# A change to a kernel

A Trainium2 kernel in raw Bass. Each change is traced through the code before it is run; then its result is given, and at the end why.

## The inputs

From the reference program:

~~~python
D_MODEL = 1024
BATCH = 1
SEQ = 256
DEPTH = 2
CTX_LEN = 256
GRID_W = 64
N_BRANCH = 3
BRANCH_W = D_MODEL // 2
RET_HEADS = 4
RET_DK = BRANCH_W // RET_HEADS
DIFF_HEADS = 4
DIFF_DV = BRANCH_W // DIFF_HEADS
DIFF_DQK = DIFF_DV // 2
MLP_GROUPS = 4
MLP_GW = BRANCH_W // MLP_GROUPS
CHUNK = 128
RET_CHUNK = 128
Q_BLOCK = 128
ROPE_BASE = 10000.0
EPS = 1e-6
KV_SIZES = (BRANCH_W, BRANCH_W, BRANCH_W, BRANCH_W)
REST_SIZES = (BRANCH_W,) * 7 + (N_BRANCH * D_MODEL,)
IN_SIZES = KV_SIZES + REST_SIZES
KV_COLS = 4 * BRANCH_W
IN_COLS = KV_COLS + 7 * BRANCH_W + N_BRANCH * D_MODEL
HEAD_DIM = 64
SB_HEADS = 8
FOX_HEADS = 8
DSA_HEADS = 8
DSA_KV_HEADS = 2
DSA_GROUP = DSA_HEADS // DSA_KV_HEADS
IDX_HEADS = 4
IDX_DIM = 64
BRANCH_WIDTH = SB_HEADS * HEAD_DIM
D_FF = 4 * D_MODEL
ROPE_THETA = 500000.0
ROT_DIM = HEAD_DIM // 4
TOPK_MAX = 256
NORM_EPS = 1e-6
COL_TOTAL = sum(COL_SIZES)
COL_SPLITS = tuple(sum(COL_SIZES[:i + 1]) for i in range(len(COL_SIZES) - 1))
def setup_inputs(seed=0):
    out = dict(first_inputs(seed))
    for name, value in second_inputs(seed + 1).items():
        if name != "x":
            out[name + "_2"] = value
    return out
def setup_inputs(seed=0):
    import zlib
    import numpy as np
    out = dict(_drawn_inputs(seed))
    spreads = {}
    factors = {'diff_lambda_k': 4.013, 'g_mix_2': 2.68, 'g_final_2': 2.712}
    for name, (base, spread) in spreads.items():
        noise = np.random.default_rng([zlib.crc32(name.encode()), seed]).standard_normal(out[name].shape)
        drawn = base * np.exp(spread * noise) if base else spread * noise
        out[name] = jnp.asarray(drawn.astype(out[name].dtype))
    for name, factor in factors.items():
        out[name] = (out[name] * factor).astype(out[name].dtype)
    return out
~~~

## The kernel

This version passes the check below. Parts that the changes do not touch are left out, as marked.

~~~python
import math
from contextlib import ExitStack, contextmanager
import numpy as np
import concourse.bass as bass
from concourse import mybir
F32, F32R, BF16, I32 = mybir.dt.float32, mybir.dt.float32r, mybir.dt.bfloat16, mybir.dt.int32
ACT, ALU, AX = mybir.ActivationFunctionType, mybir.AluOpType, mybir.AxisListType
P = 128
D = 1024
S = 256
TT = S // P
KT = D // P
CH = 512
SLAB_K = 2
MODZ, MODW, MODN = 8, 3, 256
SLOTS = 4
DEPTH = 2
# ... lines 18 to 37 left out
    def __call__(self, sem, n=1):
# ... lines 39 to 53 left out
def constants():
    p = np.arange(P)
    tok = np.arange(S, dtype=np.float32)
    rows, cols = (np.arange(S) // 64).astype(np.float32), (np.arange(S) % 64).astype(np.float32)
# ... lines 58 to 61 left out
        both = np.stack([np.cos(ang), np.sin(ang)], axis=1).astype(np.float32)
# ... lines 63 to 73 left out
    parts = dict(
        ident=np.eye(P, dtype=np.float32), pick=pick.reshape(P, -1), rope_r=angles(DK1), rope_d=angles(DH), reach=reach,
# ... lines 76 to 100 left out
def build(nc, g, out):
# ... lines 102 to 111 left out
    with ExitStack() as ctx:
        def sem(name):
            return ctx.enter_context(nc.semaphore(name))
        raw = sb("raw", [P, SLOTS, SLAB_K, CH])
        whi = sb("whi", [P, SLOTS, SLAB_K, CH], F32R)
        wlo = sb("wlo", [P, SLOTS, SLAB_K, CH], F32R)
# ... lines 118 to 131 left out
        hhi, hlo = hparts[:, 0], hparts[:, 1]
# ... lines 133 to 140 left out
        h_pairs = [[buf[:, 2 * q:2 * q + 2] for q in range(KT // 2)] for buf in (hhi, hlo)]
# ... lines 142 to 152 left out
        normed = sb_at("normed", [P, TT, D], F32, place["o"] + D * 4)
# ... lines 154 to 174 left out
        modT = sb("modT", [P, 2, KT, 2])
# ... lines 176 to 180 left out
        ident, later, every, upto = cst["ident"], cst["later"], cst["every"], cst["upto"]
# ... lines 182 to 218 left out
        gate2 = [sb_at(f"gate2_{n}", [P, TT, CH], F32, at) for n, at in enumerate((
# ... lines 220 to 230 left out
        g_banks = ctx.enter_context(nc.psum_tensor("G", [P, 4, CH], F32))
        a_banks = ctx.enter_context(nc.psum_tensor("A", [P, 4, CH], F32))
        G = [g_banks[:, i] for i in range(4)]
        A = [a_banks[:, i] for i in range(4)]
        HB = [A[2], A[3], G[2], G[3]]
        HB_EDGE = [A[2], A[3], A[2], A[3]]
        HB_FIRST = [A[0], A[1], A[3], A[2]]
        HB_OUT = [A[0], A[1], A[2], A[3]]
        PAIR = [a_banks[:, 0:2], g_banks[:, 2:4]]
# ... lines 240 to 256 left out
        gate_copied, squared = sem("gate_copied"), sem("squared")
        raw_full = [sem(f"raw_full{i}") for i in range(SLOTS)]
        hi_ready, lo_ready, weights_used = sem("hi_ready"), sem("lo_ready"), sem("weights_used")
        eps_set = sem("eps_set")
        act_step, dve_step = sem("act_step"), sem("dve_step")
        silu_c = sem("silu_c")
        lg_exp, lg_ready, lam_dot, lam_exp = sem("lg_exp"), sem("lg_ready"), sem("lam_dot"), sem("lam_exp")
        ang_ready, sin_ready = sem("ang_ready"), sem("sin_ready")
# ... lines 265 to 270 stand in the diff
            "rms_ready", "norm_ready", "h_turned", "h_high", "h_split"))
        rstd_ready = sem("rstd_ready")
        tile_turned = sem("tile_turned")
        ss_ready, x_updated, x_closed = sem("ss_ready"), sem("x_updated"), sem("x_closed")
        var_ready, dev_ready, topk_step = sem("var_ready"), sem("dev_ready"), sem("topk_step")
        rope_in, rope_done = sem("rope_in"), sem("rope_done")
        roped, turned, turned_copied = sem("roped"), sem("turned"), sem("turned_copied")
# ... lines 278 to 299 left out
        PASSES = [(False, 0, True), (True, 0, True), (False, 1, False), (True, 1, True)]
        N_CONST, N_STAGE, N_TABLE = 1, 2, (2, 3)
        N_FIRST = sizes["ident"] + sizes["pick"]
        LAYER_SLABS = 15 * SLOTS + 12 + 8 + 8 * 8
        slabs = 3 * (17 * SLOTS + 12 + 8) + 4 * SLOTS + DEPTH * LAYER_SLABS
        assert slabs % SLOTS == 0
# ... lines 306 to 325 left out
        def _(sp):
            w = Tally(sp)
            def slab(mat, row, col, slot, n=CH):
                sp.wait_ge(lo_ready, w(lo_ready))
                src = mat[bass.ds(row, SLAB_K * P), bass.ds(col, n)].rearrange("(k p) n -> p k n", p=P)
                sp.dma_start(raw[:, slot, :, 0:n], src).then_inc(raw_full[slot], 16)
# ... lines 332 to 338 left out
            def mod_slab():
# ... lines 340 to 345 left out
                src = flat["w_mod"][l * D + q * SLAB_K * P:l * D + (q + 1) * SLAB_K * P, c * CH:(c + 1) * CH]
                src = src.rearrange("(k p) n -> p k n", p=P)
                if i < 4 * SLOTS:
                    if i >= MODZ:
                        sp.wait_ge(mod_used, w(mod_used))
                    sp.dma_start(modz[:, i % MODZ], src).then_inc(modz_full[i % MODZ], 16)
                else:
                    if i >= 4 * SLOTS + MODW:
                        sp.wait_ge(modw_used, w(modw_used))
                    sp.dma_start(modw[:, i % MODW], src).then_inc(modw_full[i % MODW], 16)
# ... lines 356 to 363 left out
            def merge(wb, wo, row_b, row_o):
                for u in range(6):
                    for s in range(2):
                        slab(wb, row_b + (u % 3) * W + s * SLAB_K * P, (u // 3) * CH, 2 * (u % 2) + s)
                for s0 in (0, 2):
                    for n in range(D // CH):
                        for s in range(2):
                            slab(wo, row_o + (s0 + s) * SLAB_K * P, n * CH, 2 * n + s)
            for n, (is_x, l, full) in enumerate(PASSES):
                if full:
                    if n == 0:
                        first_chunks()
                    for c, col in enumerate([RK, RQ, DKc, DQ, RV, DV] + LATE):
                        if n == 0 and c < 3:
                            continue
                        for s in range(SLOTS):
                            slab(flat["w_in"], l * D + s * SLAB_K * P, col, s)
# ... lines 381 to 384 left out
                else:
                    with w.loop(4, {lo_ready.name: SLOTS}) as i:
# ... lines 387 to 389 left out
            for l in range(DEPTH):
# ... lines 391 to 394 left out
                with w.loop(6, {lo_ready.name: SLOTS}) as i:
                    chunk(flat["w_in_2"], l * D, i * CH + GL)
                merge(flat["w_branch_2"], flat["w_out_2"], l * 3 * W, l * D)
                def down(row):
                    for n in range(D // CH):
                        for s in range(2):
                            slab(flat["w_down_2"], row + s * SLAB_K * P, n * CH, 2 * n + s)
                chunk(flat["w_up_2"], l * D, 0)
                with w.loop(FF // CH - 1, {lo_ready.name: 2 * SLOTS}) as i:
# ... lines 404 to 406 left out
            for t in range(TT):
                for c in range(D // CH):
                    cols = slice(c * CH, (c + 1) * CH)
                    if c == 0:
                        sp.wait_ge(out_scaled, w(out_scaled))
                    else:
                        sp.wait_ge(out_ready, w(out_ready))
                    sp.dma_start(out[0][t * P:(t + 1) * P, cols], x[:, t, cols]).then_inc(out_stored, 16)
            sp.wait_ge(out_stored, w(out_stored, 16 * TT * (D // CH)))
        @block.gpsimd
# ... lines 417 to 431 stand in the diff
                low_chunks(LAYER_SLABS // SLOTS - 2 - (1 if l == DEPTH - 1 else 0))
        @block.scalar
        def _(act):
            w = Tally(act)
            def link(ins):
                ins.then_inc(act_step, 1)
                act.wait_ge(act_step, w(act_step))
            def split(slot, n=CH):
                act.wait_ge(raw_full[slot], w(raw_full[slot], 16))
                act.activation(whi[:, slot, :, 0:n], raw[:, slot, :, 0:n], ACT.Copy).then_inc(hi_ready, 1)
            def split_chunk_but_last(n=CH, beside=None):
                for s in range(SLOTS - 1):
                    act.wait_ge(weights_used, w(weights_used))
                    split(s, n)
                    if beside is not None:
                        beside(s)
            def evacuate(p, dst, func, scale=None, n=CH, beside=None):
# ... lines 449 to 453 left out
                split(SLOTS - 1, n)
                if beside is not None:
                    beside(SLOTS - 1)
            def pass_by(p):
                split_chunk_but_last()
                act.wait_ge(rope_in, w(rope_in, TT))
                split(SLOTS - 1)
            def late_slab(n, dst, banks, scale=None, func=ACT.Copy):
                c, s = divmod(n, SLOTS)
                if s < SLOTS - 1:
                    act.wait_ge(weights_used, w(weights_used))
                else:
                    for t in range(TT):
                        act.wait_ge(late_projected, w(late_projected))
                        act.activation(dst[c][t], banks[t][:], func, scale=1.0 if scale is None else scale[t])\
                           .then_inc(late_evacuated, 1)
                split(s)
            def pair_counts(n_chunks):
                d = {weights_used.name: 3 * n_chunks, projected.name: TT * n_chunks}
                return d | {raw_full[s].name: 16 * n_chunks for s in range(SLOTS)}
            def columns(dst, c):
                return [dst[:, t, bass.ds(c, CH)] for t in range(TT)]
            def norm(src):
                for t in range(TT):
                    ins = act.activation(junk[:], src[:, t], ACT.Square, accum_out=ss[:, t:t + 1])
                    link(ins)
                act.activation(rms[:, 0:TT], ss[:, 0:TT], ACT.Sqrt, bias=eps[:], scale=1.0 / D).then_inc(rms_ready, 1)
            def turned_high(scale, shift, banks=HB, quarters=range(4), high=h_pairs[0]):
                for q in quarters:
                    act.wait_ge(h_turned, w(h_turned))
# ... lines 484 to 489 left out
                    ins.then_inc(h_high, 1)
# ... lines 491 to 494 left out
            def copy_turned(dsts, scales):
                for n, (dst, scale) in enumerate(zip(dsts, scales)):
                    act.wait_ge(turned, w(turned))
                    act.activation(dst, A[n % 4][:, 0:dst.shape[-1]], ACT.Copy, scale=scale).then_inc(turned_copied, 1)
            def split_high(dsts, bank=0):
                for n, dst in enumerate(dsts, bank):
                    act.wait_ge(split_turned, w(split_turned))
                    act.activation(dst, A[n % 4][:], ACT.Copy).then_inc(split_hi, 1)
            def two_kt(buf, n=KT):
                return [buf[:, 2 * q:2 * q + 2, :].rearrange("p k s -> p (k s)") for q in range(n // 2)]
            def square_sum(src, t, n):
                part = ss[:, 2 * n + t:2 * n + t + 1]
                act.activation(junk[:, n * CH:(n + 1) * CH], src, ACT.Square, accum_out=part).then_inc(squared, 1)
# ... lines 508 to 513 left out
            def branch(u):
                act.wait_ge(weights_used, w(weights_used))
# ... lines 516 to 518 left out
            def close_by_column(ready, edge):
                for n in range(D // CH):
                    act.wait_ge(weights_used, w(weights_used))
# ... lines 522 to 526 left out
            def merge(more, in_first, final=False, beside=None, first=0, edge=None):
                for u in range(first, 6):
                    branch(u)
                    if u == 4:
                        split_high(two_kt(hhi)[0:2])
                    if beside is not None:
                        beside(u)
                for s in range(SLOTS):
                    if s == 2:
                        split_high(two_kt(hhi)[2:4], 2)
                    act.wait_ge(weights_used, w(weights_used))
                    split(s)
                if final:
                    for c in range(D // CH):
                        act.wait_ge(gate_spread, w(gate_spread))
                        act.activation(gate_row[:, c * CH:(c + 1) * CH], A[c][:], ACT.Copy).then_inc(gate_copied, 1)
                    act.activation(rms[:, 15:16], eps[:], ACT.Sqrt)
                if final:
                    for t in range(TT):
                        for n in range(D // CH):
                            if t == TT - 1:
                                act.wait_ge(weights_used, w(weights_used))
                                split(2 * n)
                            act.wait_ge(out_projected, w(out_projected))
                            square_sum(G[2 * n + t][:], t, n)
                            if t == TT - 1:
                                split(2 * n + 1)
# ... lines 554 to 558 left out
                for n in range(D // CH):
                    act.wait_ge(weights_used, w(weights_used))
                    split(2 * n)
                    for t in range(TT):
                        act.wait_ge(projected, w(projected))
                        act.activation(oproj[:, t, n * CH:(n + 1) * CH], G[2 * n + t][:], ACT.Copy).then_inc(out_evacuated, 1)
                    split(2 * n + 1)
# ... lines 566 to 573 left out
                for part in dist_parts[l]:
                    n = part.shape[1] * TT * S
                    act.dma_start(part[:].rearrange("p a n -> p (a n)"), g["k_dist"][:, at:at + n]).then_inc(tables_in, 16)
                    at += n
                act.dma_start(wsT[:], g["mlp_w_s"][l].rearrange("a j i -> j a i")).then_inc(tables_in, 16)
            def mod_copy():
                act.wait_ge(mod_used, w(mod_used, 2 * SLOTS))
# ... lines 581 to 587 stand in the diff
                    split(1 + q)
                split(3)
                for slot in range(2):
                    act.wait_ge(weights_used, w(weights_used))
                    split(slot)
                mod_copy()
                for slot in range(2, 4):
                    act.wait_ge(weights_used, w(weights_used))
                    split(slot)
# ... lines 597 to 602 left out
                for slot in range(2):
                    act.wait_ge(weights_used, w(weights_used))
                    split(slot)
                for c, col in enumerate((RK, RQ, DKc)):
                    act.wait_ge(weights_used, w(weights_used))
                    split((2 * c + 2) % SLOTS)
                    for t in range(TT):
                        act.wait_ge(projected, w(projected))
                        act.activation(z[:, t, col:col + W], (G[0:2], G[2:4], A[0:2])[c][t][:], ACT.Copy).then_inc(evacuated, 1)
                    split((2 * c + 3) % SLOTS)
            for n, (is_x, l, full) in enumerate(PASSES):
# ... lines 614 to 633 left out
                elif n == 2:
                    evacuate(0, columns(z, RK), ACT.Copy)
# ... lines 636 to 643 left out
                def copy_heads(g):
                    act.wait_ge(turned, w(turned))
                    dst, scale = heads_dst[g]
                    act.activation(dst.rearrange("p h s -> p (h s)"), A[g % 2][:], ACT.Copy, scale=scale).then_inc(turned_copied, 1)
# ... lines 648 to 716 left out
                for h in range(H1):
# ... lines 718 to 729 left out
                    for i in range(TT):
                        act.wait_ge(diff_turned, w(diff_turned))
                        act.activation(aT[:, i, 0:nk], A[2 * i][:, 0:nk], ACT.Copy).then_inc(diff_aT, 1)
                    late_slab(late, late_dst, G[2:4])
                    late += 1
                    for t in range(TT):
                        act.wait_ge(diff_out, w(diff_out))
                        act.activation(o[:, 2, t, h * P:(h + 1) * P], G[t][:, 0:P], ACT.Copy).then_inc(diff_read, 1)
# ... lines 738 to 796 left out
            def layer(l):
# ... lines 798 to 800 left out
                if l == 0:
                    for q in range(4):
                        act.wait_ge(h_turned, w(h_turned))
# ... lines 804 to 806 left out
                        ins.then_inc(h_high, 1)
# ... lines 808 to 835 left out
                def copy_weights(j):
                    act.wait_ge(sm_turned, w(sm_turned))
                    act.activation(tmp[:, j % 2, 1], PAIR[j % 2][:, :, 0:3 * P], ACT.Copy).then_inc(sm_copied, 1)
# ... lines 839 to 846 left out
                def outputs_high(j):
                    grp, q = divmod(j // 2, 2)
                    act.wait_ge(heads_out, w(heads_out))
                    act.activation(two_kt(ohi[:, grp], 4)[q], OUT[q][:], ACT.Copy).then_inc(split_hi, 1)
                late = LATE_FIRST
                for i in range(PAIRS + 2):
                    if i < PAIRS:
                        own = tmp[:, i % 2]
# ... lines 855 to 857 left out
                        act.activation(own[:, 1], own[:, 0], ACT.Ln, bias=one[:]).then_inc(sb_log, 1)
# ... lines 859 to 906 left out
                def squared_high(j):
                    for n in range(2):
                        act.wait_ge(ff_sq, w(ff_sq))
                        act.activation(squares_hi[j % 2][:, 2 * n:2 * n + 2], squares_of(j, n), ACT.Copy).then_inc(split_hi, 1)
                def step(j):
                    for s in range(SLOTS - 1):
                        act.wait_ge(weights_used, w(weights_used))
# ... lines 914 to 919 left out
                    else:
                        for n, pair in enumerate(UP_PAIRS):
                            act.wait_ge(up_done, w(up_done))
                            act.activation(frelu[:, n].rearrange("p (b s) -> p b s", b=2), pair[:, :, S:2 * S], ACT.Copy)                               .then_inc(up_copied, 1)
                        split(SLOTS - 1)
                        relu_sum()
                    for s in range(SLOTS):
                        act.wait_ge(weights_used, w(weights_used))
# ... lines 928 to 932 left out
                split(SLOTS - 1)
                step(0)
                per = {weights_used.name: 14, up_done.name: 4, up_summed.name: 4, ff_sq.name: 4}
                per |= {raw_full[s].name: 64 for s in range(SLOTS)}
# ... lines 937 to 939 left out
                if l < DEPTH - 1:
# ... lines 941 to 943 left out
                for t in range(TT):
                    for n in range(D // CH):
                        if t == TT - 1:
                            act.wait_ge(weights_used, w(weights_used))
# ... lines 948 to 951 left out
                    act.activation(x[:, t, 0:CH], frelu[:, t], ACT.Copy, scale=rstd[:, t:t + 1]).then_inc(out_scaled, 1)
            for l in range(DEPTH):
                layer(l)
        @block.vector
        def _(dve):
            w = Tally(dve)
            def link(ins):
                ins.then_inc(dve_step, 1)
                dve.wait_ge(dve_step, w(dve_step))
            def norm(src):
                dve.wait_ge(rms_ready, w(rms_ready))
                link(dve.reciprocal(rstd[:, 0:TT], rms[:, 0:TT]))
                for t in range(TT):
                    dve.tensor_scalar(normed[:, t], src[:, t], rstd[:, t:t + 1], None, ALU.mult).then_inc(norm_ready, 1)
            def stream_low(n, quarters):
                a = 0 if PASSES[n][0] else 1
                turned_low(lambda k: modT[:, 1, k, a:a + 1], lambda k: modT[:, 0, k, a:a + 1], HB_FIRST if n == 0 else HB_EDGE,
                           quarters, h_ctx_pairs if n == 2 else h_pairs)
            def turned_low(scale, shift, banks=HB, quarters=range(4), pairs=h_pairs):
                for q in quarters:
                    high, low = pairs[0][q], pairs[1][q]
                    dve.wait_ge(h_high, w(h_high))
                    parts = [(k, banks[q][:, (k % 2) * S:(k % 2 + 1) * S]) for k in range(2 * q, 2 * q + 2)]
                    if shift is not None:
                        for k, part in parts:
                            ins = dve.tensor_scalar(part, part, scale(k), shift(k), ALU.mult, ALU.add)
                        link(ins)
                        both = banks[q].rearrange("p (k s) -> p k s", k=2)
                        ins = dve.tensor_tensor(low, both, high.bitcast(F32), ALU.subtract)
                    else:
                        for k, part in parts:
# ... lines 983 to 988 stand in the diff
            mods = {"n": 0}
            def mod_accs(c):
                return [(a, A[2 + a], modacc[:, a]) for a in range(2)] if c < 6 else [(0, A[c - 4], modacc[:, c - 6])]
            def mod_slab():
                i = mods["n"]
                mods["n"] += 1
                c, q = divmod(i, SLOTS)
                slot = (4 * SLOTS + i) % MODW
                dve.wait_ge(modw_full[slot], w(modw_full[slot], 16))
                for kk in range(SLAB_K):
                    k = q * SLAB_K + kk
                    part = modw[:, slot, kk]
                    for a, bank, kept in mod_accs(c):
# ... lines 1002 to 1004 left out
                        else:
                            ins = dve.scalar_tensor_tensor(kept if k == KT - 1 else bank[:], part, row, bank[:], ALU.mult, ALU.add)
                    if kk < SLAB_K - 1:
# ... lines 1008 to 1013 left out
            def sum_rows(c):
                dve.wait_ge(rows_turned, w(rows_turned))
                for a, bank, _ in mod_accs(c):
                    ins = dve.tensor_reduce(modsum[:, c, :, a], bank[:].rearrange("p (j k) -> p j k", k=P), AX.X, ALU.add)
                ins.then_inc(rows_summed, 1)
                dve.wait_ge(rows_summed, w(rows_summed))
            def gate_rows(c, l):
                link(dve.tensor_tensor(modG[:, l], mod_rows(c, 2), bmodT[:, l, 2 * KT:].unsqueeze(2).to_broadcast([P, KT, 2]), ALU.add))
                return dve.tensor_tensor(modG[:, l], modG[:, l], gpostT[:, l].unsqueeze(2).to_broadcast([P, KT, 2]), ALU.mult)
            def first_shift_scale(half):
                ks = slice(half * KT // 2, (half + 1) * KT // 2)
# ... lines 1025 to 1027 left out
                link(dve.tensor_tensor(modT[:, :, ks], rows, bias, ALU.add))
                dve.scalar_tensor_tensor(modT[:, 1, ks], modT[:, 1, ks], 1.0, gpreT[:, 0, ks].unsqueeze(2).to_broadcast([P, KT // 2, 2]),
                                         ALU.add, ALU.mult).then_inc(modT_ready, 1)
# ... lines 1031 to 1033 left out
            def shift_scale(rows, l):
                link(dve.tensor_tensor(modT[:].rearrange("p c k a -> p (c k) a"), rows,
                                       bmodT[:, l, 0:2 * KT].unsqueeze(2).to_broadcast([P, 2 * KT, 2]), ALU.add))
                return dve.scalar_tensor_tensor(modT[:, 1], modT[:, 1], 1.0, gpreT[:, l].unsqueeze(2).to_broadcast([P, KT, 2]),
                                                ALU.add, ALU.mult)
            def first_tile(l, b):
                dve.wait_ge(tile_turned, w(tile_turned))
                for q in range(2 * b, 2 * b + 2):
# ... lines 1042 to 1047 left out
                    ins.then_inc(h_split, 1)
            def second_tile_low(l):
                for q in range(4):
                    dve.wait_ge(h_high, w(h_high))
# ... lines 1052 to 1054 left out
                    ins.then_inc(h_split, 1)
# ... lines 1056 to 1090 left out
            def split_low(dst_hi, dst_lo, banks=A):
                for n, (hi, lo) in enumerate(zip(dst_hi, dst_lo)):
                    dve.wait_ge(split_hi, w(split_hi))
                    dve.tensor_tensor(lo, banks[n % len(banks)][:], hi.bitcast(F32), ALU.subtract).then_inc(split_lo, 1)
# ... lines 1095 to 1104 left out
            def merge(gate, part, then_norm=None, direct=(), split=True, edge=None):
# ... lines 1106 to 1108 left out
                for u in range(6):
# ... lines 1110 to 1114 left out
                    for t in range(TT):
# ... lines 1116 to 1119 left out
                        else:
                            link(dve.tensor_tensor(bank[:], bank[:], gate(2 * b + n, t), ALU.mult))
                            dve.tensor_tensor(part(t, n), part(t, n), bank[:], ALU.add).then_inc(merged, 1)
# ... lines 1123 to 1132 left out
            def decay_rates():
# ... lines 1134 to 1137 left out
                link(dve.tensor_scalar(den, u, 2.0, None, ALU.add))
# ... lines 1139 to 1142 left out
                for n in range(17, 1, -2):
                    link(dve.scalar_tensor_tensor(acc, acc, 2.0 / n, t2_, ALU.add, ALU.mult))
                link(dve.scalar_tensor_tensor(acc, acc, 2.0, t1, ALU.add, ALU.mult))
                link(dve.tensor_scalar(t1, lgt[:, 0], 0.0, None, ALU.min))
                dve.tensor_tensor(lg[:].rearrange("p l d h -> p (l d h)"), t1, acc, ALU.subtract).then_inc(lg_ready, 1)
            def other_constants():
# ... lines 1149 to 1152 left out
                dve.tensor_reduce(lam[:], dq, AX.X, ALU.add).then_inc(lam_dot, 1)
            def lambdas():
                dve.wait_ge(lam_exp, w(lam_exp))
                for l in range(DEPTH):
                    start = 0.8 - 0.6 * math.exp(-0.3 * l)
                    link(dve.tensor_tensor(nlam[:, l:l + 1], lam[:, 2 * l + 1:2 * l + 2], lam[:, 2 * l:2 * l + 1], ALU.subtract))
                    link(dve.tensor_scalar(nlam[:, l:l + 1], nlam[:, l:l + 1], -start, None, ALU.add))
            def angles():
# ... lines 1161 to 1166 left out
                link(dve.tensor_scalar(ang[:, 3], ang[:, 1], 1.0 / (2 * math.pi), big, ALU.mult, ALU.add))
                link(dve.tensor_scalar(ang[:, 3], ang[:, 3], big, None, ALU.subtract))
                turn = [6.28125, 0.00193500518798828125, 2 * math.pi - 6.28125 - 0.00193500518798828125]
                src = ang[:, 1]
                for c in turn:
                    link(dve.scalar_tensor_tensor(ang[:, 2], ang[:, 3], -c, src, ALU.mult, ALU.add))
                    src = ang[:, 2]
                link(dve.tensor_scalar(ang[:, 2], ang[:, 2], math.pi, -math.pi, ALU.min, ALU.max))
                link(dve.scalar_tensor_tensor(ang[:, 3], ang[:, 2], -1.0, ang[:, 2], ALU.mult, ALU.max))
                dve.tensor_scalar(ang[:, 3], ang[:, 3], -1.0, math.pi / 2, ALU.mult, ALU.add).then_inc(ang_ready, 1)
            dve.wait_ge(ctx_in, w(ctx_in, 16))
            norm(cx)
            dve.wait_ge(params_in, w(params_in, 16))
            decay_rates()
            dve.memset(modsum[:], 0.0).then_inc(dve_step, 1)
            dve.wait_ge(dve_step, w(dve_step))
            for n, (is_x, l, full) in enumerate(PASSES):
# ... lines 1184 to 1190 stand in the diff
                        both = A[1 - h % 2][:] if l == 0 else e[:, h % 2, 0]
                        link(dve.tensor_tensor(both, both, e[:, h % 2, 1], ALU.mult))
                        dve.tensor_tensor(decay[:, h], both, dists[l][2], ALU.mult).then_inc(decay_built, 1)
                if n > 0:
                    stream_low(n, (None, (2, 3), (2, 3), (3,))[n])
                if n == 0:
                    dve.wait_ge(h_split, SLOTS)
# ... lines 1198 to 1222 left out
                if n == 2:
# ... lines 1224 to 1229 left out
                    stream_low(3, (0, 1, 2))
# ... lines 1231 to 1244 left out
                if is_x:
                    for c, (col, heads, table) in enumerate(((RK, H1, rope_r), (RQ, H1, rope_r), (DKc, 2 * H1, rope_d),
                                                             (DQ, 2 * H1, rope_d))):
                        v = z[:, :, col:col + W].rearrange("p t (h c n) -> p t h c n", h=heads, c=2)
                        for t in range(TT):
# ... lines 1250 to 1258 left out
                            dve.tensor_tensor(v[:, t, :, 1], x2, s1, ALU.add).then_inc(rope_done, 1)
# ... lines 1260 to 1284 left out
                for i in range(H1 + 1):
# ... lines 1286 to 1295 left out
                    if i >= 1:
# ... lines 1297 to 1313 left out
                        if is_x:
                            part = e[:, h % 2, 1, 0:TT * P].rearrange("p (t n) -> p t n", t=TT)
                            dve.tensor_tensor(res, inner, part, ALU.add).then_inc(ret_read, 1)
# ... lines 1317 to 1326 left out
                def mix(i):
# ... lines 1328 to 1331 left out
                    dve.scalar_tensor_tensor(e[:, i % 2, 0, 0:nk], e[:, i % 2, 1, 0:nk], rsum[:, i % 2, 1:2], e[:, i % 2, 0, 0:nk],
                                             ALU.mult, ALU.add).then_inc(diff_mixed, 1)
# ... lines 1334 to 1393 left out
            def layer(l):
# ... lines 1395 to 1437 left out
                dve.tensor_tensor(work[:, 0:P], work[:, 0:P], causal16, ALU.add).then_inc(idx_summed, 1)
# ... lines 1439 to 1461 left out
                dve.tensor_tensor(negc[2 * PART:], negr[2 * PART:], negm[2 * PART:], ALU.subtract).then_inc(cum_copied, 1)
# ... lines 1463 to 1487 left out
                for i in range(PAIRS + 2):
                    bank, own = PAIR[i % 2], tmp[:, i % 2]
                    if i < PAIRS:
# ... lines 1491 to 1494 left out
                        dve.tensor_tensor(parts[:, 0], own[:, 0], parts[:, 1].bitcast(F32), ALU.subtract).then_inc(sb_soft, 1)
# ... lines 1496 to 1531 left out
                def up_sums():
                    for n, total in enumerate(UP_SUM):
                        dve.wait_ge(up_copied, w(up_copied))
                        dve.tensor_tensor(total, total, frelu[:, n].rearrange("p (b s) -> p b s", b=2), ALU.add).then_inc(up_summed, 1)
# ... lines 1536 to 1540 left out
                def squared_low(j):
                    for n in range(2):
                        dve.wait_ge(split_hi, w(split_hi))
                        dve.tensor_tensor(squares_lo[j % 2][:, 2 * n:2 * n + 2], squares_of(j, n),
                                          squares_hi[j % 2][:, 2 * n:2 * n + 2].bitcast(F32), ALU.subtract).then_inc(split_lo, 1)
# ... lines 1546 to 1584 left out
        def _(pe):
            w = Tally(pe)
            def product(bank, hi, lo, slot, kk, n, first, last):
                pe.matmul(bank, hi, whi[:, slot, kk, 0:n], start=first, stop=False)
                pe.matmul(bank, hi, wlo[:, slot, kk, 0:n], start=False, stop=False)
                return pe.matmul(bank, lo, whi[:, slot, kk, 0:n], start=False, stop=last)
            def slab(banks, hi, lo, s, n=CH, tiles=TT, ready=projected, fresh=False, slot=None, free=None):
                pe.wait_ge(lo_ready, w(lo_ready))
                if fresh:
                    pe.wait_ge(h_split, w(h_split))
                for t in range(tiles):
                    if free is not None:
                        pe.wait_ge(free, w(free))
                    for kk in range(SLAB_K):
                        k = s * SLAB_K + kk
                        cols = slice(t * P, (t + 1) * P)
                        ins = product(banks[t][:, 0:n], hi[s][:, kk, cols], lo[s][:, kk, cols], s if slot is None else slot, kk, n,
# ... lines 1602 to 1604 left out
                if s < SLOTS - 1:
                    ins.then_inc(weights_used, 1)
            def chunk(banks, hi, lo, n=CH, free=None, tiles=TT, ready=projected, fresh=False):
                for s in range(SLOTS):
                    if s == 0 and free is not None:
                        pe.wait_ge(free, w(free, tiles))
                    slab(banks, hi, lo, s, n, tiles, ready, fresh)
            def late_slab(n, banks):
                c, s = divmod(n, SLOTS)
                slab(banks, *h_pairs, s, ready=late_projected, free=late_evacuated if s == 0 and c > 0 else None)
            def turn_heads(blocks):
                count = (len(blocks) + 1) // 2
                for n in range(count):
                    if n >= 4:
                        pe.wait_ge(turned_copied, w(turned_copied))
                    for b, blk in enumerate(blocks[2 * n:2 * n + 2]):
                        for t in range(TT):
                            ins = pe.transpose(A[n % 4][:, b * S + t * P:b * S + (t + 1) * P], blk(t), ident)
                    ins.then_inc(turned, 1)
                pe.wait_ge(turned_copied, w(turned_copied, min(count, 4)))
            def turn_split(srcs, bank=0, settle=True):
                count = len(srcs) // 2
                for n in range(bank, bank + count):
                    if n >= 4:
                        pe.wait_ge(split_lo, w(split_lo))
                    for b in range(2):
                        for t in range(TT):
                            ins = pe.transpose(A[n % 4][:, b * S + t * P:b * S + (t + 1) * P], srcs[2 * (n - bank) + b](t),
                                               ident)
                    ins.then_inc(split_turned, 1)
                if settle:
                    pe.wait_ge(split_lo, w(split_lo, min(count, 4)))
            def turn_tokens(src, banks, quarters):
                for q in quarters:
                    for b in range(2):
                        k = 2 * q + b
                        for t in range(TT):
                            ins = pe.transpose(banks[q][:, b * S + t * P:b * S + (t + 1) * P], src[:, t, k * P:(k + 1) * P], ident)
                    ins.then_inc(h_turned, 1)
            def turn_first_tile():
                pe.wait_ge(x_updated, w(x_updated))
                for b in range(2):
                    for k in range(4 * b, 4 * b + 4):
                        ins = pe.transpose(A[b][:, k % 4 * P:(k % 4 + 1) * P], x[:, 0, k * P:(k + 1) * P], ident)
                    ins.then_inc(tile_turned, 1)
            def turn_second_tile():
                for q in range(4):
                    if q % 2 == 0:
                        pe.wait_ge(x_updated, w(x_updated))
                    for k in range(2 * q, 2 * q + 2):
                        ins = pe.transpose(HB[q][:, k % 2 * P:(k % 2 + 1) * P], x[:, 1, k * P:(k + 1) * P], ident)
                    ins.then_inc(h_turned, 1)
            def chunk_by_tile():
                def part(t, s):
                    for kk in range(SLAB_K):
                        k = s * SLAB_K + kk
                        cols = slice(t * P, (t + 1) * P)
                        ins = product(G[t][:], hhi[:, k, cols], hlo[:, k, cols], s, kk, CH, k == 0, k == KT - 1)
                    return ins
                for s in range(2):
                    pe.wait_ge(lo_ready, w(lo_ready))
                    pe.wait_ge(h_split, w(h_split))
                    part(0, s)
                turn_second_tile()
                pe.wait_ge(lo_ready, w(lo_ready))
                pe.wait_ge(h_split, w(h_split))
                part(0, 2)
                for s in range(SLOTS - 1):
                    pe.wait_ge(h_split, w(h_split, 2 if s == 0 else 1))
                    part(1, s).then_inc(weights_used, 1)
                pe.wait_ge(lo_ready, w(lo_ready))
                part(0, SLOTS - 1).then_inc(projected, 1)
                pe.wait_ge(h_split, w(h_split))
# ... lines 1678 to 1681 left out
            def close_by_column(banks, hi, lo, k0, ready, split_waits=False):
                for n in range(D // CH):
                    for s in range(2):
                        pe.wait_ge(lo_ready, w(lo_ready))
                        if split_waits and n == 0:
                            pe.wait_ge(split_lo, w(split_lo))
                        for t in range(TT):
                            for kk in range(SLAB_K):
                                k = k0 + s * SLAB_K + kk
                                cols = slice(t * P, (t + 1) * P)
                                ins = product(banks[n][t][:], hi[:, k, cols], lo[:, k, cols], 2 * n + s, kk, CH,
                                              False, s == 1 and kk == SLAB_K - 1)
                            if s == 1:
                                ins.then_inc(ready, 1)
                        if s == 0:
                            ins.then_inc(weights_used, 1)
                            if n == 1:
                                turn_columns(0)
            def close_by_token(banks, hi, lo, k0, ready, split_waits=False, turn=None):
                for t in range(TT):
                    for n in range(D // CH):
                        for s in range(2):
                            if t == 0:
                                pe.wait_ge(lo_ready, w(lo_ready))
                                if split_waits and n == 0:
                                    pe.wait_ge(split_lo, w(split_lo))
                            for kk in range(SLAB_K):
                                k = k0 + s * SLAB_K + kk
                                cols = slice(t * P, (t + 1) * P)
                                ins = product(banks[n][t][:], hi[:, k, cols], lo[:, k, cols], 2 * n + s, kk, CH,
                                              False, s == 1 and kk == SLAB_K - 1)
                            if s == 1:
                                ins.then_inc(ready, 1)
                            elif t == TT - 1:
                                ins.then_inc(weights_used, 1)
                                if n == 1 and turn is not None:
                                    turn()
            def pair_counts(n):
                return {lo_ready.name: SLOTS * n, evacuated.name: TT * n}
# ... lines 1721 to 1724 left out
            def mod_slab(bank):
# ... lines 1726 to 1729 left out
                for h in range(2):
                    for kk in range(SLAB_K):
                        at = 32 * (2 * h + kk)
                        ins = pe.matmul(bank[at:at + 32, 0:MODN], cond[:, 8 + 32 * (q * SLAB_K + kk) - 2 * c:][:, 0:32],
                                        modz[:, i % MODZ, kk, h * MODN:(h + 1) * MODN], start=i % (2 * SLOTS) == 0,
                                        stop=i % (2 * SLOTS) == 2 * SLOTS - 1, skip_group_check=True)
                ins.then_inc(mod_used, 1)
            def mod_turn(bank, src):
                turned_rows = bank[:, MODN:MODN + 4 * KT].rearrange("p (c j a) -> p j c a", j=2, a=2)
                for j in range(2):
# ... lines 1740 to 1745 stand in the diff
                        pe.wait_ge(h_split, w(h_split))
                    banks = (G[0:2], G[2:4], A[0:2])[c]
                    for t in range(TT):
                        for kk in range(SLAB_K):
                            k = s * SLAB_K + kk
                            cols = slice(t * P, (t + 1) * P)
                            ins = product(banks[t][:], hhi[:, k, cols], hlo[:, k, cols], n % SLOTS, kk, CH, k == 0, k == KT - 1)
                        if s == SLOTS - 1:
                            ins.then_inc(projected, 1)
                    if s < SLOTS - 1:
                        ins.then_inc(weights_used, 1)
                pe.wait_ge(silu_c, w(silu_c))
                for i in range(2 * SLOTS):
                    if i == 5:
                        pe.wait_ge(ident_in, w(ident_in, 16))
                        pe.wait_ge(norm_ready, w(norm_ready, TT))
                        turn_tokens(normed, HB_FIRST, (0, 1))
                    mod_slab(A[2])
                pe.wait_ge(mod_copied, w(mod_copied))
                mod_turn(A[2], modrow)
# ... lines 1766 to 1772 stand in the diff
                        turn_tokens(normed, HB_FIRST, (2,))
                    if n == 4:
                        pe.wait_ge(mod_copied, w(mod_copied))
                        mod_turn(A[2], modrow)
                    if n == 5:
                        pe.wait_ge(modT_ready, w(modT_ready, 2))
                        turn_tokens(normed, HB_FIRST, (3,))
                for n, (c, s) in enumerate(HALVES[1]):
                    part(n + len(HALVES[0]), c, s, c == 0)
            def turn_rows(used, rows=2):
                pe.wait_ge(modw_used, w(modw_used, used))
                for a in range(rows):
                    for j in range(CH // P):
                        ins = pe.transpose(A[2 + a][:, j * P:(j + 1) * P], modacc[:, a, j * P:(j + 1) * P], ident)
# ... lines 1787 to 1790 left out
            def branch(u):
                b = u % 3
                for s in range(2):
                    slot = 2 * (u % 2) + s
                    pe.wait_ge(lo_ready, w(lo_ready))
                    for t in range(TT):
                        if s == 0 and u >= 2:
                            pe.wait_ge(merged, w(merged))
                        for kk in range(SLAB_K):
                            k = s * SLAB_K + kk
                            cols = slice(t * P, (t + 1) * P)
                            ins = product(G[2 * (u % 2) + t][:], ohi[:, b, k, cols], olo[:, b, k, cols], slot, kk, CH,
# ... lines 1803 to 1805 left out
                    if s == 0:
                        ins.then_inc(weights_used, 1)
            def merge(ready, y, gate=None, late_bank=False, first=0, edge=None, turn=None):
# ... lines 1809 to 1818 left out
                for s in range(2):
                    slab(G[0:2], *h_pairs, s)
# ... lines 1821 to 1842 left out
            pe.wait_ge(lo_ready, w(lo_ready, SLOTS))
            for n, (is_x, l, full) in enumerate(PASSES):
                if n == 0:
                    first_chunks()
                elif n < 3:
                    pe.wait_ge(h_split, w(h_split, 2))
                    turn_tokens(normed, HB_EDGE, (2, 3))
                else:
                    pe.wait_ge(h_split, w(h_split))
# ... lines 1852 to 1891 left out
                if n == 2:
# ... lines 1893 to 1896 left out
                    for s in range(SLOTS):
# ... lines 1898 to 1901 left out
                        elif s < SLOTS - 1:
# ... lines 1903 to 1905 left out
                            if s == 2:
                                pe.wait_ge(h_split, w(h_split))
# ... lines 1908 to 1911 left out
                elif is_x:
                    for c in range(4):
                        banks = G[2 * (c % 2):2 * (c % 2) + 2]
# ... lines 1915 to 2033 left out
            def layer(l):
# ... lines 2035 to 2088 left out
                def head_scores(i):
                    grp, p = divmod(i, PAIRS)
                    banks = [PAIR[i % 2][:, b] for b in range(2)]
# ... lines 2092 to 2145 left out
                def turn_weights(j):
                    bank, own = PAIR[j % 2], tmp[:, j % 2, 0]
# ... lines 2148 to 2182 left out
                def up(j, slabs, fresh=False):
                    for s in slabs:
                        pe.wait_ge(lo_ready, w(lo_ready))
                        if fresh:
                            pe.wait_ge(h_split, w(h_split))
                        for f in range(CH // P):
                            part = UP[j][f // 2][:, (f % 2) * S:(f % 2 + 1) * S]
                            cols = slice(f * P, (f + 1) * P)
                            for kk in range(SLAB_K):
                                k = s * SLAB_K + kk
                                high, low = whi[:, s, kk, cols], wlo[:, s, kk, cols]
# ... lines 2194 to 2199 left out
                        if s < SLOTS - 1:
                            ins.then_inc(weights_used, 1)
                def up_both():
                    for s in range(SLOTS):
                        pe.wait_ge(lo_ready, w(lo_ready))
# ... lines 2205 to 2216 left out
                        if s < SLOTS - 1:
                            ins.then_inc(weights_used, 1)
                def down(j, n):
                    for s in range(2):
                        pe.wait_ge(lo_ready, w(lo_ready))
# ... lines 2222 to 2229 left out
                        ins.then_inc(weights_used, 1)
# ... lines 2231 to 2267 left out
~~~

## The check

Each version is built for the chip and then run in the instruction-level simulator with its race detector on. The run must end, and the outputs must be finite and agree with the reference within bounds. A version can fail by a data race, a semaphore race, a deadlock, NaN or inf, wrong values, a read of memory that it has not written, or a refusal by the build. The simulator fills memory that was never written with NaN and refuses most reads of bytes that still belong to an earlier tile.

## Change 1, to the kernel above

~~~diff
--- before.py
+++ after.py
@@ -265,6 +265,7 @@
         projected, evacuated, out_projected, out_evacuated = (sem(n) for n in (
             "projected", "evacuated", "out_projected", "out_evacuated"))
         mod_turned, modT_ready = sem("mod_turned"), sem("modT_ready")
+        first_hi, first_lo = sem("first_hi"), sem("first_lo")
         decay_exp, decay_built, reach_ready = (sem(n) for n in (
             "decay_exp", "decay_built", "reach_ready"))
         rms_ready, norm_ready, h_turned, h_high, h_split = (sem(n) for n in (
@@ -417,15 +418,20 @@
         def _(pool):
             w = Tally(pool)
             pool.memset(wlo[:].bitcast(F32), 0.0).then_inc(lo_ready, SLOTS)
-            def low_chunk(n):
-                for s in range(SLOTS):
+            def low_chunk(n, slots=range(SLOTS)):
+                for s in slots:
                     pool.wait_ge(hi_ready, w(hi_ready))
                     pool.tensor_tensor(wlo[:, s, :, 0:n], raw[:, s, :, 0:n], whi[:, s, :, 0:n].bitcast(F32), ALU.subtract)\
                         .then_inc(lo_ready, 1)
             def low_chunks(count):
                 with w.loop(count, {hi_ready.name: SLOTS}) as i:
                     low_chunk(CH)
-            low_chunks((slabs - DEPTH * LAYER_SLABS) // SLOTS + 1)
+            pool.wait_ge(first_hi, w(first_hi))
+            pool.tensor_tensor(wlo[:, 0, 0], raw[:, 0, 0], whi[:, 0, 0].bitcast(F32), ALU.subtract).then_inc(first_lo, 1)
+            pool.wait_ge(hi_ready, w(hi_ready))
+            pool.tensor_tensor(wlo[:, 0, 1], raw[:, 0, 1], whi[:, 0, 1].bitcast(F32), ALU.subtract).then_inc(lo_ready, 1)
+            low_chunk(CH, range(1, SLOTS))
+            low_chunks((slabs - DEPTH * LAYER_SLABS) // SLOTS)
             for l in range(DEPTH):
                 low_chunk(NARROW)
                 low_chunk(NARROW)
@@ -581,7 +587,9 @@
                 act.activation(modrow[:], A[2][:, 0:MODN], ACT.Copy).then_inc(mod_copied, 1)
             def first_chunks():
                 mod_copy()
-                split(0)
+                act.wait_ge(raw_full[0], w(raw_full[0], 16))
+                act.activation(whi[:, 0, 0], raw[:, 0, 0], ACT.Copy).then_inc(first_hi, 1)
+                act.activation(whi[:, 0, 1], raw[:, 0, 1], ACT.Copy).then_inc(hi_ready, 1)
                 act.wait_ge(modT_ready, w(modT_ready))
                 for q in range(2):
                     stream_high(0, (q,))
@@ -983,6 +991,17 @@
                             ins = dve.scalar_tensor_tensor(low[:, k % 2], part, scale(k), high[:, k % 2].bitcast(F32),
                                                            ALU.mult, ALU.subtract)
                     ins.then_inc(h_split, 1)
+            def first_low(q, spare):
+                a = 0 if PASSES[0][0] else 1
+                high, low = h_pairs[0][q], h_pairs[1][q]
+                dve.wait_ge(h_turned, q + 1)
+                for k in range(2):
+                    ins = dve.tensor_scalar(spare[:, k * S:(k + 1) * S], HB_FIRST[q][:, k * S:(k + 1) * S],
+                                            modT[:, 1, 2 * q + k, a:a + 1],
+                                            modT[:, 0, 2 * q + k, a:a + 1], ALU.mult, ALU.add)
+                link(ins)
+                dve.wait_ge(h_high, w(h_high))
+                dve.tensor_tensor(low, spare.rearrange("p (k s) -> p k s", k=2), high.bitcast(F32), ALU.subtract).then_inc(h_split, 1)
             def token_scale():
                 dve.wait_ge(rms_ready, w(rms_ready))
                 dve.reciprocal(rstd[:, 0:TT], rms[:, 0:TT]).then_inc(rstd_ready, 1)
@@ -1184,7 +1203,11 @@
                 if n == 0:
                     for half_k in range(2):
                         first_shift_scale(half_k)
-                        stream_low(0, (2 * half_k, 2 * half_k + 1))
+                        if half_k == 0:
+                            first_low(0, G[3])
+                            first_low(1, G[2])
+                        else:
+                            stream_low(0, (2, 3))
                 def decays(heads, l):
                     for h in heads:
                         dve.wait_ge(decay_exp, w(decay_exp))
@@ -1740,6 +1763,16 @@
                     ins = pe.matmul(turned_rows[:, j], src[:, j * P:(j + 1) * P], pick[:], start=True, stop=True, skip_group_check=True)
                 ins.then_inc(mod_turned, 1)
             def first_chunks():
+                def first_part():
+                    pe.wait_ge(h_split, w(h_split))
+                    pe.wait_ge(first_lo, w(first_lo))
+                    for kk in range(SLAB_K):
+                        if kk == 1:
+                            pe.wait_ge(lo_ready, w(lo_ready))
+                        for t in range(TT):
+                            cols = slice(t * P, (t + 1) * P)
+                            ins = product(G[t][:], hhi[:, kk, cols], hlo[:, kk, cols], 0, kk, CH, kk == 0, False)
+                    ins.then_inc(weights_used, 1)
                 def part(n, c, s, fresh=False):
                     pe.wait_ge(lo_ready, w(lo_ready))
                     if fresh:
@@ -1766,7 +1799,10 @@
                 for r in range(28):
                     pe.transpose(A[3][:, r % 4 * P:(r % 4 + 1) * P], normed[:, 0, r % 8 * P:(r % 8 + 1) * P], ident)
                 for n, (c, s) in enumerate(HALVES[0]):
-                    part(n, c, s, c == 0)
+                    if n == 0:
+                        first_part()
+                    else:
+                        part(n, c, s, c == 0)
                     for _ in range((0, 0, 0, 4, 4, 0)[n]):
                         mod_slab(A[2])
                     if n == 3:
~~~

### Trace

1. The hunks in order.
   - Semaphores `first_hi` and `first_lo` are added.
   - Pool: the first chunk is unrolled. Slot 0 is split by kk into `wlo[:,0,0]` (increments `first_lo`) and `wlo[:,0,1]` (increments `lo_ready`), then slots 1..3 follow. The loop has one trip fewer.
   - ACT: `split(0)` becomes two activations, incrementing `first_hi` and `hi_ready`.
   - DVE: a new `first_low(q, spare)` reads `HB_FIRST[q]`, `modT` and `hhi`, and writes the PSUM bank `spare` and `hlo`.
   - DVE call site: `first_low(0, G[3])` and `first_low(1, G[2])` replace `stream_low(0, (0, 1))`. Half 1 keeps `stream_low(0, (2, 3))`.
   - PE: `first_part()` is defined, and replaces `part(0, c, s, ...)` for n == 0, with G[0] and G[1] as its banks.

2. Pool counts. The old trips were X+1 chunks with X = (slabs - DEPTH*LAYER_SLABS)//SLOTS. The new form is 1 slab (slot 0), 3 slabs (slots 1..3) and X chunks, so again 4(X+1) slabs. `lo_ready` after the memset is 4, then 5 (slot 0), 6, 7, 8. `hi_ready` is waited at 1, 2, 3, 4 and then in the loop. ACT gives `hi_ready` 1 from the kk = 1 activation and `first_hi` 1 from kk = 0. The totals agree with the old ones.

3. Is raw slot 0 free when SP refills it? SP waits on `lo_ready`, which the second Pool instruction increments. The first Pool instruction reads `raw[:,0,0]`. By the Trainium skill's GPSIMD page each core works through its own share in order, and the second instruction completes only when all eight cores are done. So both shares are finished at the increment. ACT's kk = 0 read finished before `first_hi`, on which Pool waited. This closes.

4. The new product. PE has passed `lo_ready` >= 4 before `first_chunks`. `first_part` waits `h_split` 1 and `first_lo` 1. At kk = 0 it reads `whi[:,0,0]` and `wlo[:,0,0]`, both complete because Pool waited on `first_hi`. At kk = 1 it waits `lo_ready` 5, which covers kk = 1 of both. G[0] and G[1] start at kk == 0 with start=True and keep stop False. `weights_used` gets one increment, as part with s = 0 gave. No count drifts, and the kk-outer order keeps one group per bank.

5. Are G[3] and G[2] free as spare? PE writes G[2:4] for c = 1. The HALVES list is not printed, but c == 0 parts are the fresh ones. The c = 0 parts take `h_split` 1 and 2, the second after `first_low(1, G[2])` has read its spare. With c = 0 ahead of c = 1 the spare banks are not shared. `spare` is written with fp32 by DVE, and `link(ins)` orders both writes before the subtract, as the increment comes on the later DVE instruction. This closes as far as the lines show.

6. Waits on `h_turned`: an absolute q+1, so 1 and then 2. PE's `turn_tokens(normed, HB_FIRST, (0, 1))` increments it once per quarter. It is monotone here and only PE increments it. Deadlock? PE turns these at i == 5 of the first eight mod slabs, before `mod_turn`, and does not depend on DVE's low parts. No cycle.

7. What orders `modT` for the new reader? The last printed line of `first_shift_scale` is `dve.scalar_tensor_tensor(modT[:, 1, ks], ...).then_inc(modT_ready, 1)`. The shift half was linked earlier, but on the printed lines this scale write is only signalled. Formerly DVE went to `turned_low`, whose first line waits `h_high`. ACT increments `h_high` after `act.wait_ge(modT_ready, ...)`, so the write was complete before DVE read `modT[:, 1, k]`.

8. Now `first_low(0, G[3])` waits only `h_turned` >= 1. For q = 0, k = 0 it reads `modT[:, 1, 0, a:a+1]` as a per-partition scalar. Does `h_turned` imply the modT write? PE incremented it at i == 5, before `mod_turn`, whereas the DVE write comes after the mod rows are turned. So the wait is already satisfied and orders nothing. The link in `first_low` comes after the two reads. The `h_high` wait also comes after them.

9. Does queue order on DVE cover it? The Trainium skill's VectorE page says that DRAIN does not make a same-engine read-after-write safe, and that a [P,1] result used as the next op's scalar operand is read stale. On the printed lines that would be this pair: the ks = 0..3 write, then the scalar read of k = 0. Three lines after the increment are left out. No printed line waits on `modT_ready` from DVE, so on the printed lines the pair is unordered.

10. The PSUM side of the same instruction. ACT in `stream_high(0, (q,))` waits `modT_ready` and `h_turned`, and reads `HB_FIRST[0]` = A[0] to make the high part. DVE reads A[0] in `first_low` after `h_turned` as well. Before the change DVE waited `h_high` first, so the two accesses were serial. Now both may read A[0], all four quadrants, at once, and likewise A[1] for q = 1. The Trainium skill's PSUM page says that two engines on one bank and quadrant collide, reads against reads included. Nothing orders these reads.

11. Remaining places. PE's next write to A[0] and A[1] is for c = 2, after `h_split` 2. DVE waits `h_high` before each `h_split`, so both readers are done. For q = 2, 3 `turned_low` keeps its `h_high` waits, whose tally continues at 3 after two waits in `first_low`. Those close.

12. Weighing. Counts, weights and spare banks hold. Two orderings were lost with the `h_high` wait moved behind the reads: the `modT` scale read straight after its unsignalled-for write, and the simultaneous ACT and DVE access of A[0] and A[1]. Both belong to the same class. The first is met on every schedule unless an unprinted line waits on `modT_ready`, and the second depends on how the checker treats two readers. The forecast is a data race at the first `tensor_scalar` of `first_low`.

Verdict before the run: it fails with a data race (chance of passing: 24 in 100).

### Result

The version failed with a data race.

~~~text
PsumBankConflict: PSUM bank conflict (core 0): DVE READ(A) and the earlier Activation READ(A) both use PSUM bank 4, partitions 0-31, and nothing orders them: the earlier instruction is Activation instruction #12 and engine DVE is only synchronized with Activation instructions through #9.
Prior Instruction I-1453 : ACT Activation wait:S[h_turned]>=1 out=[dt.float32r@hparts_64_set:[[4096, 128], [1, 256]]] in=[dt.float32@A_set:[[2048, 128], [1, 256]], dt.float32@modT_102_set+1:[[32, 128], [1, 1]], dt.float32@modT_102_set+17:[[32, 128], [1, 1]], 0] func=ActivationFunctionType.Identity 
Current Instruction I-4392 : DVE TensorScalarPtr wait:S[h_turned]>=1 out=[dt.float32@G_set+1536:[[2048, 128], [1, 256]]] in=[dt.float32@A_set:[[2048, 128], [1, 256]], dt.float32@modT_102_set+17:[[32, 128], [1, 1]], dt.float32@modT_102_set+1:[[32, 128], [1, 1]]] op0=AluOpType.mult reverse0=False op1=AluOpType.add reverse1=False apply_transpose=False is_tensor_scalar_addr=False is_scalar_tensor_tensor=False is_tensor_tensor_scan=False negate_second_output=False 
~~~

## Trying a fix

Step 10 found this fault: "PSUM bank 4" is A[0], Activation #12 writes the high part in `hparts`, and I-4392 is the first `tensor_scalar` of `first_low`. A second transposed copy in the spare banks keeps the overlap. Step 9's `modT` pair also needs a wait, unless one of the left-out lines has it.

~~~diff
--- before.py
+++ after.py
@@ -995,7 +995,8 @@
                 a = 0 if PASSES[0][0] else 1
                 high, low = h_pairs[0][q], h_pairs[1][q]
+                dve.wait_ge(modT_ready, 1)
                 dve.wait_ge(h_turned, q + 1)
                 for k in range(2):
-                    ins = dve.tensor_scalar(spare[:, k * S:(k + 1) * S], HB_FIRST[q][:, k * S:(k + 1) * S],
+                    ins = dve.tensor_scalar(spare[:, k * S:(k + 1) * S], spare[:, k * S:(k + 1) * S],
                                             modT[:, 1, 2 * q + k, a:a + 1],
                                             modT[:, 0, 2 * q + k, a:a + 1], ALU.mult, ALU.add)
@@ -1793,4 +1794,8 @@
                         pe.wait_ge(ident_in, w(ident_in, 16))
                         pe.wait_ge(norm_ready, w(norm_ready, TT))
+                        for k in range(4):
+                            for t in range(TT):
+                                pe.transpose(G[3 - k // 2][:, k % 2 * S + t * P:k % 2 * S + (t + 1) * P],
+                                             normed[:, t, k * P:(k + 1) * P], ident)
                         turn_tokens(normed, HB_FIRST, (0, 1))
                     mod_slab(A[2])
~~~

ACT reads A[0] and A[1] while DVE works in place on G[3] and G[2]. The copies precede the `h_turned` increments on PE, so the existing waits cover them, and no semaphore count changes. The wait for `modT_ready` 1 orders the scalar reads. The main risk is an earlier use of G[2] or G[3] in a left-out line; a second fault hidden behind the first is also possible. A pass is likelier than not. Chance of passing: 77 in 100.

The patched version passed the check.

The separate banks removed the conflict: the added wait is for DVE's own increment of `modT_ready` and orders no read by ACT. The patched version was not run on a chip. It cures the fault, for A[0] and A[1] alike, and keeps the overlap with ACT at the price of eight more transposes on PE. "Step 9's `modT` pair also needs a wait" rests on the lines left out after the increment: neither run reported that pair, and the added wait was not tested alone.

## Why change 1 failed

The deciding rule comes from the message and the PSUM page that step 10 names: two engines on one bank and quadrant must be ordered, even two readers. Before the change, `turned_low` waited for `h_high` ahead of any use of the bank.

A chip would be harmed when the reads overlap: the page gives a `PSUM_COLLISION` error and mostly wrong data for colliding readers. The failing version was not run on a chip.

The trace in hindsight. The forecast of a data race at the first `tensor_scalar` of `first_low` was right, and step 10 found the reported cause. Step 12 ranks it second, behind the `modT` read, and says it "depends on how the checker treats two readers"; the message shows that READ against READ is refused. Step 12 also calls the `modT` write "unsignalled-for"; it carries `.then_inc(modT_ready, 1)`, as step 7 says, and what is not printed is a DVE wait on it before these reads.

The `modT` suspicion of steps 8 and 9 stays unsettled: the patched version adds the wait, and the failing run reported the bank alone. So "Two orderings were lost" in step 12 is borne out for the bank only. Step 5 rests on the unprinted HALVES.

To carry over. When an access to a PSUM bank is moved from behind another engine's completion to the semaphore that released that engine, check whether both engines now use the same bank and a common quadrant unordered, reads against reads included.
